# A change to a kernel

A Trainium2 kernel in Tile for eight cores. Each change is traced through the code before it is run; then its result is given, and at the end why.

## The inputs

From the reference program:

~~~python
D_MODEL = 1024
BATCH = 1
SEQ = 256
DEPTH = 1
MOBA_HEADS = 8
MOBA_HEAD_DIM = 64
MOBA_WIDTH = MOBA_HEADS * MOBA_HEAD_DIM
MOBA_BLOCK = 256
MOBA_TOPK = 3
MOBA_Q_CHUNK = 16
ROPE_THETA = 10000.0
GLA_HEADS = 4
GLA_DK = D_MODEL // 4
GLA_DV = D_MODEL // 2
GLA_HEAD_K = GLA_DK // GLA_HEADS
GLA_HEAD_V = GLA_DV // GLA_HEADS
GLA_GATE_RANK = 16
GLA_GATE_NORM = 16.0
GLA_CHUNK = 64
N_BRANCH = 2
RMS_EPS = 1e-6
NEG_INF = -1e30
IN_SPLITS = (
    MOBA_WIDTH, MOBA_WIDTH, MOBA_WIDTH, MOBA_WIDTH,
    GLA_DK, GLA_DK, GLA_DV, GLA_DV,
    GLA_GATE_RANK,
    D_MODEL, D_MODEL,
)
N_IN = sum(IN_SPLITS)
kernel_name = "hybrid_moba_gla_gated_merge"
_drawn_inputs = setup_float32
def setup_float32(seed: int = 0) -> dict:
    key = jax.random.key(0)
    ks = jax.random.split(key, 11)
    nrm = jax.random.normal
    return {
        "x": nrm(ks[0], (BATCH, SEQ, D_MODEL), jnp.float32),
        "norm_in_g": 1.0 + 0.01 * nrm(ks[1], (DEPTH, D_MODEL), jnp.float32),
        "w_in": nrm(ks[2], (DEPTH, D_MODEL, N_IN), jnp.float32) * D_MODEL ** -0.5,
        "b_merge": 0.01 * nrm(ks[3], (DEPTH, N_BRANCH, D_MODEL), jnp.float32),
        "w_gla_fg2": nrm(ks[4], (DEPTH, GLA_GATE_RANK, GLA_DK), jnp.float32) * GLA_GATE_RANK ** -0.5,
        "b_gla_fg": 0.1 * nrm(ks[5], (DEPTH, GLA_DK), jnp.float32),
        "gla_norm_g": 1.0 + 0.01 * nrm(ks[6], (DEPTH, GLA_HEAD_V), jnp.float32),
        "w_proj_a": nrm(ks[7], (DEPTH, MOBA_WIDTH, D_MODEL), jnp.float32) * MOBA_WIDTH ** -0.5,
        "w_proj_b": nrm(ks[8], (DEPTH, GLA_DV, D_MODEL), jnp.float32) * GLA_DV ** -0.5,
        "w_out": nrm(ks[9], (DEPTH, D_MODEL, D_MODEL), jnp.float32) * D_MODEL ** -0.5,
        "norm_f_g": 1.0 + 0.01 * nrm(ks[10], (D_MODEL,), jnp.float32),
    }
def setup_float32(seed=0):
    import zlib
    import numpy as np
    out = dict(_drawn_inputs(seed))
    spreads = {}
    factors = {'norm_in_g': 8.0,
     'b_merge': 43.487,
     'b_gla_fg': 4.095,
     'gla_norm_g': 60.027,
     'norm_f_g': 34.052}
    for name, (base, spread) in spreads.items():
        noise = np.random.default_rng([zlib.crc32(name.encode()), seed]).standard_normal(out[name].shape)
        drawn = base * np.exp(spread * noise) if base else spread * noise
        out[name] = __import__('jax').numpy.asarray(drawn.astype(out[name].dtype))
    for name, factor in factors.items():
        out[name] = (out[name] * factor).astype(out[name].dtype)
    return out
def setup_inputs():
    return {k: jnp.asarray(v).astype(jnp.bfloat16) for k, v in setup_float32(0).items()}
~~~

## The kernel

This version passes the check below.

~~~python
import ml_dtypes
import numpy as np
import concourse.bass as bass
from concourse import mybir
F32 = mybir.dt.float32
BF = mybir.dt.bfloat16
U16 = mybir.dt.uint16
ACT = mybir.ActivationFunctionType
ALU = mybir.AluOpType
AX = mybir.AxisListType
GROUPS = [list(range(8))]
COLS8 = ("core_a", "core_b", "hbm")
HEAD4 = ("core_a", "core_b")
EMAX = 2.0**115
def input_shard_spec():
    return {
        "w_proj_a": (None, None, COLS8),
        "w_proj_b": (None, None, COLS8),
        "w_out": (None, None, COLS8),
        "b_merge": (None, None, COLS8),
        "w_gla_fg2": (None, None, HEAD4),
        "b_gla_fg": (None, HEAD4),
        "gla_norm_g": (None, "hbm"),
        "norm_f_g": (COLS8,),
    }
def _rope_tables():
    half = 32
    inv = 1.0 / (10000.0 ** (np.arange(half, dtype=np.float64) / half))
    ang = np.arange(256, dtype=np.float64)[None, :] * inv[:, None]
    cos, sin = np.cos(ang), np.sin(ang)
    c = np.concatenate([cos, cos], 0)
    s = np.concatenate([sin, -sin], 0)
    tab = np.stack([np.concatenate([c * 0.125, c], 0), np.concatenate([s * 0.125, s], 0)], 1)
    return tab.astype(ml_dtypes.bfloat16)
def kernel(tc, ins, outs):
    nc = tc.nc
    x, out = ins["x"][0], outs[0][0]
    rope = nc.inline_tensor(_rope_tables(), name="rope_tab")
    W = ins["w_in"][0].rearrange("(p k) n -> p k n", k=8)
    V, A, G, PE, SP = nc.vector, nc.scalar, nc.gpsimd, nc.tensor, nc.sync
    mm = PE.matmul
    with (
        tc.sbuf_pool(name="sb", bufs=1) as sb,
        tc.psum_pool(name="ps", bufs=8) as pp,
        tc.manual_schedule(),
    ):
        def ps(shape, dt=F32):
            return pp.tile(shape, dt, tag="ps", name="pst")
        def T(shape, dt, name):
            return sb.tile(shape, dt, name=name)
        OAB = T([128, 8, 256], BF, "OAB")
        M = T([128, 8, 256], BF, "M")
        F = T([128, 8, 256], BF, "F")
        SQ = T([128, 8, 2], F32, "SQ")
        xt = [T([128, 1024], BF, f"xt{i}") for i in range(2)]
        g_in = T([128, 8], BF, "g_in")
        w_gf = T([128, 8, 32], BF, "w_gf")
        w_gqk = T([128, 8, 128], BF, "w_gqk")
        w_mqk = T([128, 8, 128], BF, "w_mqk")
        w_gv = T([128, 8, 128], BF, "w_gv")
        w_mv = T([128, 8, 64], BF, "w_mv")
        w_gate = T([128, 8, 128], BF, "w_gate")
        w_ga = T([128, 8, 128], BF, "w_ga")
        w_gb = T([128, 8, 128], BF, "w_gb")
        rt = T([128, 2, 256], BF, "rt")
        cst = T([128, 2, 384], BF, "cst")
        wpab = T([128, 8, 128], BF, "wpab")
        wo = T([128, 8, 128], BF, "wo")
        xres = T([128, 2, 128], BF, "xres")
        wfg = T([128, 64], BF, "wfg")
        bfg = T([128, 64], BF, "bfg")
        gng = T([128, 1], BF, "gng")
        bm = T([128, 2], BF, "bm")
        gf = T([128, 128], BF, "gf")
        V.memset(wfg[:], 0.0)
        V.memset(w_gf[:, :, 16:32], 0.0)
        SP.dma_start(out=xt[0][:], in_=x[0:128, :])
        A.dma_start(out=g_in[:], in_=ins["norm_in_g"][0].rearrange("(p k) -> p k", k=8))
        A.dma_start(out=xt[1][:], in_=x[128:256, :])
        A.dma_start(out=bfg[:], in_=ins["b_gla_fg"][0].partition_broadcast(128))
        A.preload_act_table_set("natural_log_exp_and_others")
        pid = SP.partition_id()
        par = pid % 2
        head = pid // 2
        SP.dma_start(out=w_gf[:, :, 0:16], in_=W[:, :, 3584:3600])
        def wload(tile, specs):
            at = 0
            for off, n in specs:
                SP.dma_start(out=tile[:, :, at : at + n], in_=W[:, :, bass.ds(off, n)])
                at += n
        wload(w_gqk, [(head * 64 + 2048, 64), (head * 64 + 2304, 64)])
        wload(w_mqk, [(pid * 64, 64), (pid * 64 + 512, 64)])
        SP.dma_start(out=rt[:], in_=rope[:, :, :])
        wload(w_gate, [(pid * 64 + 1536, 64), (pid * 64 + 3072, 64)])
        wload(w_gv, [(pid * 64 + 2560, 64), (head * 128 + 64 - par * 64 + 2560, 64)])
        wload(w_mv, [(pid * 64 + 1024, 64)])
        SP.dma_start(out=gng[64:128, :], in_=ins["gla_norm_g"][0].rearrange("(p o) -> p o", o=1))
        SP.dma_start(out=bm[:], in_=ins["b_merge"][0].rearrange("b p -> p b"))
        wload(w_gb, [(pid * 128 + 4624, 128)])
        wload(w_ga, [(pid * 128 + 3600, 128)])
        SP.dma_start(out=gf[:], in_=ins["norm_f_g"][:].partition_broadcast(128))
        SP.dma_start(out=wpab[0:64], in_=ins["w_proj_a"][0].rearrange("(k p) n -> p k n", p=64))
        SP.dma_start(out=wpab[64:128], in_=ins["w_proj_b"][0].rearrange("(k p) n -> p k n", p=64))
        SP.dma_start(out=xres[:], in_=x.rearrange("(a p) d -> p a d", p=128)[:, :, bass.ds(pid * 128, 128)])
        ones = T([128, 128], BF, "ones")
        ident = T([128, 128], BF, "ident")
        onesf = T([128, 128], F32, "onesf")
        perm = T([128, 128], BF, "perm")
        tri = T([128, 128], BF, "tri")
        zero = T([128, 512], BF, "zero")
        V.memset(zero[:], 0.0)
        G.memset(ones[:], 1.0)
        G.affine_select(out=ident[:], in_=ones[:], pattern=[[-1, 128]], compare_op=ALU.is_equal, fill=0.0, base=0, channel_multiplier=1)
        for g in range(4):
            G.dma_start(out=wfg[32 * g : 32 * g + 16, :], in_=ins["w_gla_fg2"][0])
        V.memset(onesf[:], 1.0)
        epsb = T([128, 1], F32, "epsb")
        V.memset(epsb[:], 1e-6)
        eps64 = T([128, 1], F32, "eps64")
        V.memset(eps64[:], 64e-6)
        qb_ = T([64, 256], BF, "qb_")
        kb_ = T([64, 256], BF, "kb_")
        V.memset(qb_[:], 0.0)
        V.memset(kb_[:], 0.0)
        Ab = T([128, 3, 128], BF, "Ab")
        V.memset(Ab[:], 0.0)
        vm = T([128, 2, 64], BF, "vm")
        def warm(n, w=512):
            t = ps([128, w])
            for _ in range(n):
                mm(t[:], zero[:, 0:128], zero[:, 0:w], start=True, stop=True, skip_group_check=True)
        warm(5)
        pv = perm[:].rearrange("p (b h i) -> p b h i", b=2, h=2)
        iv = ident[:].rearrange("p (b h i) -> p b h i", b=2, h=2)
        G.tensor_copy(pv[:, :, 0, :], iv[:, :, 1, :])
        G.tensor_copy(pv[:, :, 1, :], iv[:, :, 0, :])
        G.affine_select(out=tri[:], in_=zero[:, 0:128], pattern=[[-1, 128]], compare_op=ALU.is_ge, fill=-1e30, base=0, channel_multiplier=1)
        with tc.collective(replica_groups=GROUPS, shared_outs=[OAB[:], M[:], F[:], SQ[:]], sems=5) as cc:
            s1, s2, s3, s4, s5 = cc.sems
            sel = G.affine_select
            cq, ck = cst[:, 0], cst[:, 1]
            mid = T([128, 128], BF, "mid")
            upto = cq[:, 256:384]
            past = ck[:, 256:384]
            def blk(ap, side, w):
                return ap.rearrange("p (n h w) -> p n h w", h=2, w=w)[:, :, side, :]
            def tri3(ap, w):
                return ap.rearrange("p (n w) -> p n w", w=w)
            sel(out=upto, in_=ones[:], pattern=[[1, 128]], compare_op=ALU.is_ge, fill=0.0, base=0, channel_multiplier=-1)
            sel(out=tri3(mid[:], 32), in_=tri3(ones[:], 32), pattern=[[32, 4], [0, 32]], compare_op=ALU.is_ge, fill=0.0, base=15, channel_multiplier=-1)
            G.tensor_tensor(cq[:, 0:128], upto, mid[:], ALU.subtract)
            G.tensor_tensor(ck[:, 0:128], mid[:], upto, ALU.subtract)
            sel(out=past, in_=ones[:], pattern=[[-1, 128]], compare_op=ALU.is_ge, fill=0.0, base=-1, channel_multiplier=1)
            for w, at in ((64, 128), (32, 192)):
                n = 64 // w
                sel(out=tri3(cq[:, at : at + 64], w), in_=blk(upto, 1, w), pattern=[[-2 * w, n], [0, w]], compare_op=ALU.is_ge, fill=0.0, base=-w, channel_multiplier=1)
                sel(out=tri3(ck[:, at : at + 64], w), in_=blk(past, 0, w), pattern=[[2 * w, n], [0, w]], compare_op=ALU.is_ge, fill=0.0, base=w - 1, channel_multiplier=-1)
            hT = T([128, 8, 256], BF, "hT")
            G8 = T([128, 8, 128], BF, "G8")
            ssq = T([128, 2], F32, "ssq")
            rstd = T([128, 2], F32, "rstd")
            lnx = T([128, 2], F32, "lnx")
            junk = T([128, 1024], BF, "junk")
            R = T([128, 256], F32, "R")
            dg = T([128, 2, 128], F32, "dg")
            rb = ps([128, 256])
            gfp = ps([128, 256])
            V.tensor_copy(G8[:], g_in[:].unsqueeze(2).to_broadcast([128, 8, 128]))
            for i in range(2):
                xv = xt[i][:].rearrange("t (p k) -> t k p", k=8)
                for h in range(2):
                    tp = ps([128, 4, 128], BF)
                    ks = slice(4 * h, 4 * h + 4)
                    for k in range(4):
                        PE.transpose(tp[:, k, :], xv[:, 4 * h + k, :], ident[:])
                    V.tensor_tensor(hT[:, ks, 128 * i : 128 * i + 128], tp[:], G8[:, ks], ALU.mult)
            A.activation(junk[:], xt[0][:], ACT.Square, accum_out=ssq[:, 0:1])
            A.activation(junk[:], xt[1][:], ACT.Square, accum_out=ssq[:, 1:2])
            A.activation(lnx[:], ssq[:], ACT.Ln, bias=epsb[:], scale=1.0 / 1024)
            A.activation(rstd[:], lnx[:], ACT.Exp, scale=-0.5)
            for i in range(2):
                A.mul(dg[:, i, :], ident[:], rstd[:, i : i + 1])
            gfT = T([128, 256], BF, "gfT")
            for i in range(2):
                tk = slice(128 * i, 128 * i + 128)
                for k in range(2):
                    for g in range(4):
                        mm(gfp[32 * g : 32 * g + 32, tk], w_gf[:, 2 * g + k, :], hT[:, 2 * g + k, tk], start=(k == 0), stop=(k == 1), tile_position=(0, 32 * g), skip_group_check=True)
            V.tensor_copy(gfT[:], gfp[:])
            def projT(w, n, between=None, at=4):
                t = ps([n, 256])
                for k in range(8):
                    if between and k == at:
                        between()
                    mm(t[:], w[:, k, :], hT[:, k, :], start=(k == 0), stop=(k == 7))
                return t
            def projN(w, n, evac):
                for i in range(2):
                    t = ps([128, n])
                    for k in range(8):
                        mm(t[:], hT[:, k, 128 * i : 128 * i + 128], w[:, k, :], start=(k == 0), stop=(k == 7))
                    evac(i, t)
            gngf = T([128, 1], F32, "gngf")
            nbm = T([128, 2], F32, "nbm")
            zp = [ps([128, 64]) for _ in range(2)]
            def zmm():
                for i in range(2):
                    mm(zp[i][:], gfT[:, 128 * i : 128 * i + 128], wfg[:], start=True, stop=True)
                for i in range(2):
                    mm(rb[:, 128 * i : 128 * i + 128], onesf[:], dg[:, i, :], start=True, stop=True)
            gqkp = projT(w_gqk, 128, zmm)
            z = T([128, 2, 64], F32, "z")
            za = T([128, 2, 64], F32, "za")
            L = T([128, 2, 64], BF, "L")
            for i in range(2):
                V.scalar_tensor_tensor(z[:, i], zp[i][:], rstd[:, i : i + 1], bfg[:], ALU.mult, ALU.add)
            A.activation(za[:], z[:], ACT.Abs)
            V.tensor_copy(R[:], rb[:])
            V.tensor_scalar(z[:], z[:], 0.0, None, ALU.min)
            A.activation(za[:], za[:], ACT.Exp, scale=-1.0)
            A.activation(za[:], za[:], ACT.Ln, bias=1.0)
            gqk = T([128, 256], BF, "gqk")
            V.tensor_tensor(L[:], z[:], za[:], ALU.subtract)
            V.tensor_tensor(gqk[:], gqkp[:], R[:], ALU.mult)
            mqkp = projT(w_mqk, 128)
            mqk = T([128, 256], BF, "mqk")
            A.copy(mqk[:], mqkp[:])
            RT = T([128, 2, 256], BF, "RT")
            t12 = T([128, 2, 256], BF, "t12")
            G.tensor_tensor(RT[:], rt[:], R[:].unsqueeze(1).to_broadcast([128, 2, 256]), ALU.mult)
            G.tensor_copy(gngf[64:128, :], gng[64:128, :])
            G.tensor_scalar(nbm[:], bm[:], -1.0, None, ALU.mult)
            El = T([128, 256], BF, "El")
            Ev = T([128, 384], BF, "Ev")
            Dl = ps([128, 256])
            Dv = ps([128, 384])
            sides = [slice(0, 64), slice(64, 128)]
            for i in range(2):
                for a, pr in enumerate(sides):
                    mm(Dl[pr, 128 * i : 128 * i + 128], L[:, i], cst[:, a, 0:128], start=True, stop=True)
            A.activation(El[:], Dl[:], ACT.Exp, scale=1.0 / 16)
            for i in range(2):
                for a, pr in enumerate(sides):
                    o = Dv[pr, 0:256].rearrange("p (l t w) -> p t l w", l=2, t=2)[:, i]
                    mm(o, L[:, i], cst[:, a, 128:256], start=True, stop=True)
            for a, pr in enumerate(sides):
                mm(Dv[pr, 256:384], L[:, 1 - a], cst[:, a, 256:384], start=True, stop=True)
            A.activation(Ev[:], Dv[:], ACT.Exp, scale=1.0 / 16)
            V.tensor_tensor(t12[:], mqk[:].unsqueeze(1).to_broadcast([128, 2, 256]), RT[:], ALU.mult)
            qkp = [ps([64, 256]) for _ in range(2)]
            qkr = [T([64, 256], BF, f"qkr{s}") for s in range(2)]
            def rotary():
                for a, pr in enumerate(sides):
                    mm(qkp[a][:], ident[:, pr], t12[:, 0, :], start=True, stop=False)
                    mm(qkp[a][:], perm[:, pr], t12[:, 1, :], start=False, stop=True)
            gtp = projT(w_gate, 128, rotary)
            zg = T([128, 256], F32, "zg")
            eg = T([128, 256], F32, "eg")
            Gt = T([128, 256], F32, "Gt")
            for a in range(2):
                A.copy(qkr[a][:], qkp[a][:])
            qr, kr = qkr
            ql = T([64, 256], BF, "ql")
            kl = T([64, 256], BF, "kl")
            qa_ = T([64, 128], BF, "qa_")
            ka_ = T([64, 128], BF, "ka_")
            qc_ = T([64, 128], BF, "qc_")
            kc_ = T([64, 128], BF, "kc_")
            def v4(ap, w, side):
                return ap.rearrange("p (n h w) -> p n h w", h=2, w=w)[:, :, side, :]
            def v3(ap, w):
                return ap.rearrange("p (n w) -> p n w", w=w)
            V.tensor_scalar(El[:], El[:], EMAX, 1.0 / EMAX, ALU.min, ALU.max)
            V.tensor_tensor(ql[:], El[0:64, :], gqk[0:64, :], ALU.mult)
            V.tensor_tensor(kl[:], El[64:128, :], gqk[64:128, :], ALU.mult)
            V.tensor_tensor(v4(qb_[:], 64, 1), v3(Ev[0:64, 0:128], 64), v4(gqk[0:64, :], 64, 1), ALU.mult)
            V.tensor_tensor(v4(kb_[:], 64, 0), v3(Ev[64:128, 0:128], 64), v4(gqk[64:128, :], 64, 0), ALU.mult)
            V.tensor_tensor(v3(qc_[:], 32), v3(Ev[0:64, 128:256], 32), v4(gqk[0:64, :], 32, 1), ALU.mult)
            V.tensor_tensor(v3(kc_[:], 32), v3(Ev[64:128, 128:256], 32), v4(gqk[64:128, :], 32, 0), ALU.mult)
            V.tensor_tensor(qa_[:], Ev[0:64, 256:384], gqk[0:64, 128:256], ALU.mult)
            V.tensor_tensor(ka_[:], Ev[64:128, 256:384], gqk[64:128, 0:128], ALU.mult)
            V.tensor_tensor(zg[:], gtp[:], R[:], ALU.mult)
            A.activation(eg[:], zg[:], ACT.Exp, scale=-1.0)
            Sp = ps([128, 384])
            mm(Sp[:, 0:128], ident[:], tri[:], start=True, stop=False, skip_group_check=True)
            mm(Sp[:, 256:384], ident[:], tri[:], start=False, stop=False, skip_group_check=True)
            mm(Sp[:, 0:128], qr[:, 0:128], kr[:, 0:128], start=False, stop=False, skip_group_check=True)
            mm(Sp[:, 128:256], qr[:, 128:256], kr[:, 0:128], start=False, stop=False, skip_group_check=True)
            mm(Sp[:, 256:384], qr[:, 128:256], kr[:, 128:256], start=False, stop=True, skip_group_check=True)
            Ap = ps([128, 3, 128])
            mm(Ap[:, 0, :], kb_[:, 0:128], qb_[:, 0:128], start=True, stop=False, skip_group_check=True)
            mm(Ap[:, 2, :], kb_[:, 128:256], qb_[:, 128:256], start=False, stop=False, skip_group_check=True)
            mm(Ap[:, 1, :], ka_[:], qa_[:], start=False, stop=False, skip_group_check=True)
            for t in range(2):
                for j in range(2):
                    c = 32 * (2 * t + j)
                    mm(Ap[64 * j : 64 * j + 32, 2 * t, 64 * j + 32 : 64 * j + 64], kc_[:, c : c + 32], qc_[:, c : c + 32], start=False, stop=False, skip_group_check=True)
                for j in range(4):
                    c = 32 * (4 * t + j)
                    mm(Ap[32 * j : 32 * j + 32, 2 * t, 32 * j : 32 * j + 32], kl[:, c : c + 32], ql[:, c : c + 32], start=False, stop=(t == 1 and j == 3), skip_group_check=True)
            nmx = T([128, 2], F32, "nmx")
            lsum = T([128, 2], F32, "lsum")
            rl = T([128, 2], F32, "rl")
            Pb = T([128, 384], BF, "Pb")
            parts = ((0, 128), (128, 384))
            def pexp(i):
                a0, a1 = parts[i]
                A.activation(Pb[:, a0:a1], Sp[:, a0:a1], ACT.Exp, bias=nmx[:, i : i + 1], accum_out=lsum[:, i : i + 1])
            for i, (a0, a1) in enumerate(parts):
                V.tensor_reduce(nmx[:, i : i + 1], Sp[:, a0:a1], AX.X, ALU.max, negate=True)
            V.tensor_scalar(eg[:], eg[:], 2.0**60, None, ALU.min)
            A.copy(Ab[:, 1, :], Ap[:, 1, :])
            for t in (0, 2):
                V.copy_predicated(Ab[:, t, :], upto.bitcast(U16), Ap[:, t, :])
            pexp(0)
            pexp(1)
            vg = T([128, 2, 128], BF, "vg")
            def gvout(i, t):
                if i == 0:
                    V.tensor_scalar(vg[:, i, :], t[:], rstd[:, i : i + 1], None, ALU.mult)
                else:
                    A.activation(eg[:], eg[:], ACT.Ln, bias=1.0)
                    A.mul(vg[:, i, :], t[:], rstd[:, i : i + 1])
            projN(w_gv, 128, gvout)
            A.activation(eg[:], eg[:], ACT.Exp, scale=-1.0)
            for i, (a0, a1) in enumerate(parts):
                V.reciprocal(rl[:, i : i + 1], lsum[:, i : i + 1])
                V.tensor_scalar(Pb[:, a0:a1], Pb[:, a0:a1], rl[:, i : i + 1], None, ALU.mult)
            V.tensor_tensor(Gt[:], zg[:], eg[:], ALU.mult)
            zz = T([128, 2, 256], F32, "zz")
            def sig1(j):
                V.tensor_tensor(zz[:, j], gp[j][:], R[:], ALU.mult)
                A.activation(zz[:, j], zz[:, j], ACT.Exp, scale=-1.0, bias=nbm[:, j : j + 1])
            def sig2(j):
                V.tensor_scalar(zz[:, j], zz[:, j], 2.0**60, None, ALU.min)
                A.activation(zz[:, j], zz[:, j], ACT.Ln, bias=1.0)
                A.activation(zz[:, j], zz[:, j], ACT.Exp, scale=-1.0)
            obp = ps([128, 256])
            mm(obp[:], vg[:, 0, :], Ab[:, 0:2, :], start=True, stop=False, skip_group_check=True)
            mm(obp[:, 128:256], vg[:, 1, :], Ab[:, 2, :], start=False, stop=True, skip_group_check=True)
            sq = T([128, 256], BF, "sq")
            A.activation(sq[:], obp[:], ACT.Square)
            PT = T([128, 384], BF, "PT")
            PTp = ps([128, 384], BF)
            for j in range(3):
                PE.transpose(PTp[:, 128 * j : 128 * j + 128], Pb[:, 128 * j : 128 * j + 128], ident[:])
            V.tensor_copy(PT[:], PTp[:])
            ssp = ps([128, 256])
            def mvout(i, t):
                A.mul(vm[:, i], t[:], rstd[:, i : i + 1])
                if i == 0:
                    mm(ssp[:], ones[:], sq[:], start=True, stop=True)
            projN(w_mv, 64, mvout)
            lno = T([128, 256], F32, "lno")
            ro = T([128, 256], F32, "ro")
            obg = T([128, 256], F32, "obg")
            oa = T([64, 256], BF, "oa")
            ob = T([128, 256], BF, "ob")
            oap = ps([64, 256])
            def pv():
                mm(oap[:], vm[:, 0, :], PT[:, 0:256], start=True, stop=False, skip_group_check=True)
                mm(oap[:, 128:256], vm[:, 1, :], PT[:, 256:384], start=False, stop=True, skip_group_check=True)
            gp_b = projT(w_gb, 128, pv)
            gp = [projT(w_ga, 128), gp_b]
            A.activation(lno[64:128, :], ssp[64:128, :], ACT.Ln, bias=eps64[64:128, :], scale=1.0 / 128)
            A.activation(ro[64:128, :], lno[64:128, :], ACT.Exp, scale=-0.5)
            V.scalar_tensor_tensor(obg[64:128, :], obp[0:64, :], gngf[64:128, :], Gt[64:128, :], ALU.mult, ALU.mult)
            V.tensor_tensor(ob[64:128, :], obg[64:128, :], ro[64:128, :], ALU.mult)
            V.tensor_tensor(oa[:], oap[:], Gt[0:64, :], ALU.mult)
            mg = T([128, 256], BF, "mg")
            fin = T([128, 256], BF, "fin")
            sqf = T([128, 2], F32, "sqf")
            inc2 = cc.remote_dma_broadcast_einops(OAB[64:128], ob[64:128, :], remote_sem=s2, repeat="R p t -> S p R t")
            inc1 = cc.remote_dma_broadcast_einops(OAB[0:64], oa[:], remote_sem=s1, repeat="R p t -> S p R t")
            G.dma_start(out=wo[:], in_=ins["w_out"][0].rearrange("(k p) n -> p k n", p=128))
            sig1(1)
            sig2(1)
            sig1(0)
            sig2(0)
            ym = T([128, 2, 256], BF, "ym")
            yp = [ps([128, 256]) for _ in range(2)]
            for j in (1, 0):
                pr = sides[j]
                cc.wait_inc((s1, s2)[j], (inc1, inc2)[j], acquire=[OAB[pr]])
                for r in range(8):
                    mm(yp[j][:], wpab[pr, r, :], OAB[pr, r, :], start=(r == 0), stop=(r == 7))
                V.tensor_tensor(ym[:, j], yp[j][:], zz[:, j], ALU.mult)
            V.tensor_tensor(mg[:], ym[:, 0], ym[:, 1], ALU.add)
            inc3 = cc.remote_dma_broadcast_einops(M[:], mg[:], remote_sem=s3, repeat="R p t -> S p R t")
            cc.wait_inc(s3, inc3, acquire=[M[:]])
            warm(7)
            op = [ps([128, 128]) for _ in range(2)]
            for i in range(2):
                mm(op[i][:], ident[:], xres[:, i], start=True, stop=False)
            for i in range(2):
                for r in range(8):
                    mm(op[i][:], M[:, r, 128 * i : 128 * i + 128], wo[:, r, :], start=False, stop=(r == 7))
                A.activation(junk[:, 0:128], op[i][:], ACT.Square, accum_out=sqf[:, i : i + 1])
                V.tensor_tensor(fin[:, 128 * i : 128 * i + 128], op[i][:], gf[:], ALU.mult)
            inc5 = cc.remote_dma_broadcast_einops(SQ[:], sqf[:], remote_sem=s5, repeat="R p t -> S p R t")
            inc4 = cc.remote_dma_broadcast_einops(F[:], fin[:], remote_sem=s4, repeat="R p t -> S p R t")
            cc.wait_inc(s5, inc5, acquire=[SQ[:]])
            tot = T([128, 2], F32, "tot")
            lnf = T([128, 2], F32, "lnf")
            rf = T([128, 2], F32, "rf")
            V.tensor_reduce(tot[:], SQ[:].rearrange("p r i -> p i r"), AX.X, ALU.add)
            A.activation(lnf[:], tot[:], ACT.Ln, bias=epsb[:], scale=1.0 / 1024)
            A.activation(rf[:], lnf[:], ACT.Exp, scale=-0.5)
            cc.wait_inc(s4, inc4, acquire=[F[:]])
        yo = T([128, 2, 1024], BF, "yo")
        for i, r0, eng, q in ((0, 0, V, SP), (1, 0, A, A), (0, 4, V, SP), (1, 4, V, SP)):
            src = F[:, r0 : r0 + 4, 128 * i : 128 * i + 128]
            cs = slice(128 * r0, 128 * r0 + 512)
            dst = yo[:, i, cs].rearrange("p (r d) -> p r d", r=4)
            if eng is V:
                V.tensor_scalar(dst, src, rf[:, i : i + 1], None, ALU.mult)
            else:
                A.mul(dst, src, rf[:, i : i + 1])
            q.dma_start(out=out[128 * i : 128 * i + 128, cs], in_=yo[:, i, cs])
~~~

## The check

Each version is built for the chip and then run in the instruction-level simulator with its race detector on. The run must end, and the outputs must be finite and agree with the reference within bounds. A version can fail by a data race, a semaphore race, a deadlock, NaN or inf, wrong values, a read of memory that it has not written, or a refusal by the build. The simulator fills memory that was never written with NaN and refuses most reads of bytes that still belong to an earlier tile. Tile gives a tile its slot at its first write; tiles of one tag take their slots in the order in which the code first writes them, while other ready work may be reordered; a deadlock over slots is found when the kernel is built.

## Change 1, to the kernel above

~~~diff
--- before.py
+++ after.py
@@ -201,7 +201,7 @@
                         mm(t[:], hT[:, k, 128 * i : 128 * i + 128], w[:, k, :], start=(k == 0), stop=(k == 7))
                     evac(i, t)
             gngf = T([128, 1], F32, "gngf")
-            nbm = T([128, 2], F32, "nbm")
+            bmf = T([128, 2], F32, "bmf")
             zp = [ps([128, 64]) for _ in range(2)]
             def zmm():
                 for i in range(2):
@@ -229,7 +229,7 @@
             t12 = T([128, 2, 256], BF, "t12")
             G.tensor_tensor(RT[:], rt[:], R[:].unsqueeze(1).to_broadcast([128, 2, 256]), ALU.mult)
             G.tensor_copy(gngf[64:128, :], gng[64:128, :])
-            G.tensor_scalar(nbm[:], bm[:], -1.0, None, ALU.mult)
+            G.tensor_copy(bmf[:], bm[:])
             El = T([128, 256], BF, "El")
             Ev = T([128, 384], BF, "Ev")
             Dl = ps([128, 256])
@@ -309,53 +309,46 @@
             for i, (a0, a1) in enumerate(parts):
                 V.tensor_reduce(nmx[:, i : i + 1], Sp[:, a0:a1], AX.X, ALU.max, negate=True)
             V.tensor_scalar(eg[:], eg[:], 2.0**60, None, ALU.min)
+            pexp(0)
             A.copy(Ab[:, 1, :], Ap[:, 1, :])
+            pexp(1)
+            A.activation(eg[:], eg[:], ACT.Ln, bias=1.0)
+            A.activation(eg[:], eg[:], ACT.Exp, scale=-1.0)
             for t in (0, 2):
                 V.copy_predicated(Ab[:, t, :], upto.bitcast(U16), Ap[:, t, :])
-            pexp(0)
-            pexp(1)
             vg = T([128, 2, 128], BF, "vg")
             def gvout(i, t):
+                V.tensor_scalar(vg[:, i, :], t[:], rstd[:, i : i + 1], None, ALU.mult)
                 if i == 0:
-                    V.tensor_scalar(vg[:, i, :], t[:], rstd[:, i : i + 1], None, ALU.mult)
-                else:
-                    A.activation(eg[:], eg[:], ACT.Ln, bias=1.0)
-                    A.mul(vg[:, i, :], t[:], rstd[:, i : i + 1])
+                    for j in range(2):
+                        V.reciprocal(rl[:, j : j + 1], lsum[:, j : j + 1])
             projN(w_gv, 128, gvout)
-            A.activation(eg[:], eg[:], ACT.Exp, scale=-1.0)
             for i, (a0, a1) in enumerate(parts):
-                V.reciprocal(rl[:, i : i + 1], lsum[:, i : i + 1])
                 V.tensor_scalar(Pb[:, a0:a1], Pb[:, a0:a1], rl[:, i : i + 1], None, ALU.mult)
             V.tensor_tensor(Gt[:], zg[:], eg[:], ALU.mult)
             zz = T([128, 2, 256], F32, "zz")
-            def sig1(j):
+            def sig(j):
                 V.tensor_tensor(zz[:, j], gp[j][:], R[:], ALU.mult)
-                A.activation(zz[:, j], zz[:, j], ACT.Exp, scale=-1.0, bias=nbm[:, j : j + 1])
-            def sig2(j):
-                V.tensor_scalar(zz[:, j], zz[:, j], 2.0**60, None, ALU.min)
-                A.activation(zz[:, j], zz[:, j], ACT.Ln, bias=1.0)
-                A.activation(zz[:, j], zz[:, j], ACT.Exp, scale=-1.0)
+                A.activation(zz[:, j], zz[:, j], ACT.Sigmoid, bias=bmf[:, j : j + 1])
             obp = ps([128, 256])
             mm(obp[:], vg[:, 0, :], Ab[:, 0:2, :], start=True, stop=False, skip_group_check=True)
             mm(obp[:, 128:256], vg[:, 1, :], Ab[:, 2, :], start=False, stop=True, skip_group_check=True)
             sq = T([128, 256], BF, "sq")
             A.activation(sq[:], obp[:], ACT.Square)
             PT = T([128, 384], BF, "PT")
+            projN(w_mv, 64, lambda i, t: A.mul(vm[:, i], t[:], rstd[:, i : i + 1]))
+            ssp = ps([128, 256])
+            mm(ssp[:], ones[:], sq[:], start=True, stop=True)
             PTp = ps([128, 384], BF)
             for j in range(3):
                 PE.transpose(PTp[:, 128 * j : 128 * j + 128], Pb[:, 128 * j : 128 * j + 128], ident[:])
-            V.tensor_copy(PT[:], PTp[:])
-            ssp = ps([128, 256])
-            def mvout(i, t):
-                A.mul(vm[:, i], t[:], rstd[:, i : i + 1])
-                if i == 0:
-                    mm(ssp[:], ones[:], sq[:], start=True, stop=True)
-            projN(w_mv, 64, mvout)
             lno = T([128, 256], F32, "lno")
             ro = T([128, 256], F32, "ro")
             obg = T([128, 256], F32, "obg")
             oa = T([64, 256], BF, "oa")
             ob = T([128, 256], BF, "ob")
+            V.scalar_tensor_tensor(obg[64:128, :], obp[0:64, :], gngf[64:128, :], Gt[64:128, :], ALU.mult, ALU.mult)
+            V.tensor_copy(PT[:], PTp[:])
             oap = ps([64, 256])
             def pv():
                 mm(oap[:], vm[:, 0, :], PT[:, 0:256], start=True, stop=False, skip_group_check=True)
@@ -364,7 +357,7 @@
             gp = [projT(w_ga, 128), gp_b]
             A.activation(lno[64:128, :], ssp[64:128, :], ACT.Ln, bias=eps64[64:128, :], scale=1.0 / 128)
             A.activation(ro[64:128, :], lno[64:128, :], ACT.Exp, scale=-0.5)
-            V.scalar_tensor_tensor(obg[64:128, :], obp[0:64, :], gngf[64:128, :], Gt[64:128, :], ALU.mult, ALU.mult)
+            A.preload_act_table_set("sigmoid_and_others")
             V.tensor_tensor(ob[64:128, :], obg[64:128, :], ro[64:128, :], ALU.mult)
             V.tensor_tensor(oa[:], oap[:], Gt[0:64, :], ALU.mult)
             mg = T([128, 256], BF, "mg")
@@ -373,10 +366,9 @@
             inc2 = cc.remote_dma_broadcast_einops(OAB[64:128], ob[64:128, :], remote_sem=s2, repeat="R p t -> S p R t")
             inc1 = cc.remote_dma_broadcast_einops(OAB[0:64], oa[:], remote_sem=s1, repeat="R p t -> S p R t")
             G.dma_start(out=wo[:], in_=ins["w_out"][0].rearrange("(k p) n -> p k n", p=128))
-            sig1(1)
-            sig2(1)
-            sig1(0)
-            sig2(0)
+            sig(1)
+            sig(0)
+            A.preload_act_table_set("natural_log_exp_and_others")
             ym = T([128, 2, 256], BF, "ym")
             yp = [ps([128, 256]) for _ in range(2)]
             for j in (1, 0):
~~~

### Trace

1. Hunks in order.
- `nbm` becomes `bmf`, same `[128, 2]` F32.
- `G.tensor_copy(bmf[:], bm[:])` replaces the multiply by -1.
- On A: `pexp(0)`, Ab copy, `pexp(1)`, then Ln and Exp of `eg`, all placed ahead of the V `copy_predicated` calls.
- `gvout` does both `vg` halves on V, with the two reciprocals after half 0.
- `sig1`/`sig2` become one `sig` with `ACT.Sigmoid`.
- The mv projection and `ssp` move ahead of the `PTp` transposes.
- `obg` moves up, ahead of the PT copy.
- Two table preloads are added around `sig(1)`, `sig(0)`.

PSUM tag `ps` (8 slots) changes its order of first writes. No semaphore line changes.

2. Name and shape of `bmf`. The writer is G, reading `bm`, which the SP load fills. Its only reader is `bias=bmf[:, j : j + 1]`, a `[128,1]` F32 SBUF pointer. `nbm` has no reader left: `sig1`, which held the only one, is gone. G touches only SBUF here. The copy comes before `sig` in the code, so it is a tracked dependency.

3. Arithmetic of `sig`. Before: e = exp(-(g·R) - b), clamped, then exp(-ln(1+e)) = 1/(1+e), the sigmoid of g·R + b. After: Sigmoid(1·zz + bmf) = sigmoid(g·R + b). The sign of the bias flips together with the scale, so the value is the same. The clamp at 2^60 guarded the Ln; with no Ln and no exponential intermediate it has nothing left to guard, and a saturated Sigmoid is finite. Both `sig(1)` and `sig(0)` run before the reads `V.tensor_tensor(ym[:, j], yp[j][:], zz[:, j], ALU.mult)`, so both halves of `zz` are written.

4. Is the right table active for each A instruction? A's sequence near the switch is: Ln `lno`, Exp `ro`, preload `sigmoid_and_others`, Sigmoid j=1, Sigmoid j=0, preload `natural_log_exp_and_others`, then Square with `sqf`, Ln `lnf`, Exp `rf`. The Trainium skill (ScalarE: Activation LUTs) names both sets, with sigmoid as the anchor of the first, and exp and ln both in the second; it warns that a function missing from the active set silently gives wrong values. No Ln or Exp lies between the preloads, and no Sigmoid lies outside them. Square already ran under the second set for `ssq` and `sq`. The order on A is the code's order under `tc.manual_schedule()`, and the engine's queue is FIFO. The table state is consistent.

5. `eg` chain. A's Exp of `zg` writes `eg`; V's min clamps it; then A's Ln with bias 1.0 and A's Exp with scale -1.0; then V's `V.tensor_tensor(Gt[:], zg[:], eg[:], ALU.mult)`. Previously Ln sat in `gvout` at i=1 and Exp after `projN`. The new place is still after the clamp in code and before Gt. No intervening reader of `eg` exists.

6. Softmax. Could a reciprocal read an unfinished `lsum`? Both `pexp` calls precede `projN(w_gv...)` in code. In `gvout` i=0 the loop j=0,1 reads `lsum[:, 0:1]` and `lsum[:, 1:2]`, both accumulator outputs already issued, and the tracked cross-engine dependency makes V wait on A. At i=1 no reciprocal repeats. Then Pb columns 0:128 and 128:384 are scaled by `rl` 0 and 1, and the transposes come later in code than the scaling. The inner `j` is local to `gvout`, so it disturbs nothing.

7. Does any two-engine access meet in one PSUM bank?
- Sp: V's two reduces are coded before `pexp`. `pexp(0)` and `pexp(1)` are both on A.
- Ap: A copies `Ap[:, 1, :]`, then V's predicated copies read t=0 and 2.
- obp: A squares it, then V's moved `obg` reads `obp[0:64, :]`.

Each pair is within one tile, where Tile serializes two engines on one bank in code order. The Square of obp is coded before `obg`, so there is one direction only and no cycle.

8. Operands of the moved `obg`: `gngf[64:128]` from G, far earlier; `Gt[64:128]` from V, just above; obp after both its matmuls. There is one PSUM tensor input, and the SBUF tensor, scalar and output all start at partition 64. It is legal and its inputs are written.

9. Slots: count first writes.
- 1 is warm, 2–5 tp, 6 gfp, 7 gqkp, 8 and 9 zp, 10 rb, 11 mqkp, 12 Dl, 13 Dv.
- 14 is gtp, 15 and 16 qkp, 17 Sp, 18 Ap, 19 and 20 gv, 21 obp.
- New order from there: 22 mv0, 23 mv1, 24 ssp, 25 PTp, 26 gp_b, 27 oap, 28 ga, 29 yp[1], 30 yp[0], 31 warm(7), 32 and 33 op.

With eight slots, taking the oldest for each:
- 22 needs gtp (last read by `zg`).
- 23 and 24 need qkp0 and qkp1 (A copies).
- 25 needs Sp (last read `pexp(1)`).
- 26 needs Ap (`copy_predicated`).
- 27 and 28 need the gv tiles (the `vg` writes).
- 29 needs obp (`obg`).
- 30 and 31 need mv0 and mv1 (the `vm` multiplies).
- 32 needs ssp (the `lno` Ln).
- 33 needs PTp (the PT copy).

Every releasing read is coded before the requester, so no request waits on a later instruction. A free-list allocation is no worse: live at 28 are ssp, gp_b, oap and ga, with mv and PTp possibly pending, seven or fewer.

10. Cross-engine cycle through the reordered middle.
- PE: gv0, gv1, obp (needs vg, Ab), mv0, mv1, ssp (needs sq), transposes (need Pb), gb with `pv` at k=4 (needs PT and vm), ga.
- A: pexp, Ab, pexp, Ln, Exp, sq (needs obp), vm0, vm1, lno (needs ssp).
- V: copies, vg0, reciprocals, vg1, Pb, Gt, obg (needs obp, sq), PT (needs transposes), ob (needs ro), oa (needs oap).

A's sq before vm waits only on obp, which PE issues before mv. V's obg before PT waits on nothing PE issues after the transposes. `ob` waits on ro, which waits on ssp, issued on PE before the transposes. All edges run forward in the code.

11. Accumulation flags. `ssp` is one start/stop matmul in its own bank; its position no longer interrupts the mv group. The PTp transposes overwrite their own columns. `vm[:, 0]` and `vm[:, 1]` are both written by the lambda before `pv` reads them. `sq` and `ones` are both full 128-row BF tiles. Nothing accumulates onto another group.

12. Remote traffic. `inc2` sends ob, `inc1` sends oa, both written before in code; the waits on s1 and s2 with OAB are untouched, as are s3–s5. No wait was removed with a block.

13. Weighing. No fault emerged. The riskiest new access is the Sigmoid under a switched table set, closed by `A.preload_act_table_set("sigmoid_and_others")` ahead of `sig(1)` and the return preload after `sig(0)`. The next is the slot order around PTp, closed because `pexp(1)` releases Sp far earlier. What remains open is whether the builder accepts a mid-kernel preload, which no printed line shows; the first such call already builds. The forecast is a pass, with agreeing values.

Verdict before the run: it passes the check (chance of passing: 90 in 100).

### Result

The version passed the check.

## Why change 1 passed

A near version read memory that it had not written, or went out of bounds:

~~~text
concourse.bass_interp.WorkerFailure: Worker process crashed during simulation: 1 (exit code 1), 2 (exit code 1), 3 (exit code 1), 4 (exit code 1), 5 (exit code 1), 6 (exit code 1), 7 (exit code 1), 8 (exit code 1)
Worker 1 raised RuntimeError: Attempt to read data for sbuf tensor PT_433 (id: 82) accessed memory that's uninitialized
(The other workers' errors are in this exception's `raised`, and on stderr.)
~~~

From that version to this one:

~~~diff
--- before.py
+++ after.py
@@ -348,4 +348,6 @@
             oa = T([64, 256], BF, "oa")
             ob = T([128, 256], BF, "ob")
+            V.scalar_tensor_tensor(obg[64:128, :], obp[0:64, :], gngf[64:128, :], Gt[64:128, :], ALU.mult, ALU.mult)
+            V.tensor_copy(PT[:], PTp[:])
             oap = ps([64, 256])
             def pv():
@@ -357,6 +359,4 @@
             A.activation(ro[64:128, :], lno[64:128, :], ACT.Exp, scale=-0.5)
             A.preload_act_table_set("sigmoid_and_others")
-            V.scalar_tensor_tensor(obg[64:128, :], obp[0:64, :], gngf[64:128, :], Gt[64:128, :], ALU.mult, ALU.mult)
-            V.tensor_copy(PT[:], PTp[:])
             V.tensor_tensor(ob[64:128, :], obg[64:128, :], ro[64:128, :], ALU.mult)
             V.tensor_tensor(oa[:], oap[:], Gt[0:64, :], ALU.mult)
~~~

The change moves `V.tensor_copy(PT[:], PTp[:])` to a later place. It could most easily have broken against `pv`, whose matmuls read `PT[:, 0:256]` and `PT[:, 256:384]` and are issued inside `projT(w_gb, 128, pv)`, after that projection's fourth matmul.

A read is ordered after a write only if the write comes earlier in the code. Here the copy stands before `oap = ps([64, 256])`, so before `pv`. It is the only writer of `PT`, covers all 384 columns, and follows the three transposes into `PTp`.

In the near version, the copy and the `obg` instruction came after `A.preload_act_table_set("sigmoid_and_others")`, past both projections. `pv` then read `PT` before any write, which is the message's "sbuf tensor PT_433 ... accessed memory that's uninitialized". The message does not name the reader, but in the printed kernel `pv` holds the only reads of `PT`. Unlike `Ab`, `PT` gets no earlier memset.

The rule comes from the code's order and the message.

The other risks also close. `Sigmoid` with scale 1 and `bmf` equals the old Exp, Ln, Exp chain. Only the two Sigmoids stand between the preloads, and the Trainium skill places exp and ln together in the set that is restored. A run on a chip is not run.

The trace in hindsight. The forecast was right. Step 10 decided the point the near version broke: it lists "`pv` at k=4 (needs PT and vm)" and says all edges run forward. It never quotes that the copy precedes the `pv` call, and step 13 ranked the table switch as the riskiest access instead.

Step 9's sum at 28 adds up: ssp, gp_b, oap and ga are four, and two mv tiles and PTp make seven, which fits `bufs=8`. Those three cannot in fact be pending there, because `pv` runs on PE before ga and needs `vm` and `PT`, so fewer than seven are live. Its numbering of the 33 first writes recounts correctly. Step 11 is wrong that `ssp` used to interrupt the mv group: its old place lay between the two mv tiles' groups, each of them whole.

The result settles step 13's open doubt: the build accepts preloads in mid-kernel. No step rested on left-out lines.

To carry over. When a PSUM evacuation copy is moved past a projection that takes a callback, find where the callback issues its matmuls, and check that the copy into their SBUF operand stands before that call.
